# A change to a kernel

A Trainium2 kernel in raw Bass. Each change is traced through the code before it is run; then its result is given, and at the end why.

## The inputs

From the reference program:

~~~python
D_MODEL = 1024
BATCH = 1
SEQ = 256
DEPTH = 1
N_META = 16
CHUNK = 128
PAD_FRONT = CHUNK - N_META
D_MIX = D_MODEL
RET_HEADS = 4
RET_DK = D_MIX // 2 // RET_HEADS
RET_DV = D_MIX // 2 // RET_HEADS
MLSTM_HEADS = 4
MLSTM_DH = D_MIX // 2 // MLSTM_HEADS
CONV_K = 5
N_EXPERTS = 16
EC_CAPACITY = 2
D_FF = 128 * ((8 * D_MODEL // 3 + 127) // 128)
ROPE_BASE = 10000.0
EPS = 1e-6
NEG = -1e30
RET_QK = RET_HEADS * RET_DK
RET_V = RET_HEADS * RET_DV
ML_W = MLSTM_HEADS * MLSTM_DH
N_GATES = 4 * MLSTM_HEADS
PROJ_SIZES = (RET_QK, RET_QK, RET_V, RET_V, ML_W, ML_W, ML_W, ML_W, N_GATES)
PROJ_COLS = sum(PROJ_SIZES)
SPLIT_AT = tuple(int(s) for s in np.cumsum(PROJ_SIZES)[:-1])
DEPTH_2 = 2
N_EVEN = (DEPTH_2 + 1) // 2
N_ODD = DEPTH_2 // 2
NEG_INF = -1e30
Q_BLOCK = 128
FOX_WIDTH = D_MODEL // 2
FOX_HEAD_DIM = 64
FOX_HEADS = FOX_WIDTH // FOX_HEAD_DIM
SC_WIDTH = D_MODEL - FOX_WIDTH
SC_GROUPS = SC_WIDTH // 64
SC_K = 3
LRU_WIDTH = D_MODEL
LRU_BW = 256
RG_CONV_K = 4
def setup_inputs(seed=0):
    out = dict(first_inputs(seed))
    for name, value in second_inputs(seed + 1).items():
        if name != "x":
            out[name + "_2"] = value
    return out
def setup_inputs(seed=0):
    import zlib
    import numpy as np
    out = dict(_drawn_inputs(seed))
    spreads = {}
    factors = {'conv_b': 4.062,
     'g_mix_post_2': 2.719,
     'g_cross_pre_2': 3.533,
     'g_cross_post_2': 3.046,
     'g_ffn_pre_2': 2.792,
     'g_ffn_post_2': 4.259,
     'c_conv_b_2': 4.679,
     'c_b_a_2': 60.135,
     'c_b_i_2': 23.503}
    for name, (base, spread) in spreads.items():
        noise = np.random.default_rng([zlib.crc32(name.encode()), seed]).standard_normal(out[name].shape)
        drawn = base * np.exp(spread * noise) if base else spread * noise
        out[name] = jnp.asarray(drawn.astype(out[name].dtype))
    for name, factor in factors.items():
        out[name] = (out[name] * factor).astype(out[name].dtype)
    return out
~~~

## The kernel

This version passes the check below. Parts that the changes do not touch are left out, as marked.

~~~python
from contextlib import ExitStack
import numpy as np
import concourse.bass as bass
from concourse import mybir
P = 128
F32 = mybir.dt.float32
F32R = mybir.dt.float32r
U32 = mybir.dt.uint32
ALU = mybir.AluOpType
ACT = mybir.ActivationFunctionType
AX = mybir.AxisListType
D = 1024
KT = D // P
# ... lines 14 to 19 left out
EXP = 16
CAP = 2 * T // EXP
DFF = 2816
FT = DFF // P
# ... lines 24 to 27 left out
SLOTS = 11
# ... lines 29 to 31 left out
ESLOTS = 8
DOWN_END = [-(-DFF * (g + 1) // D) for g in range(ESLOTS)]
DOWN_SLOT = [(D * (j + 1) - 1) // DFF for j in range(FT)]
# ... lines 35 to 49 left out
B_A_AT = P * VEC_AT["c_b_a_2"][0] + VEC_AT["c_b_a_2"][1]
LAM_AT = P * VEC_AT["c_lam_2"][0] + VEC_AT["c_lam_2"][1]
# ... lines 52 to 59 stand in the diff
    return 4 * sum(at < e or (at == e and (what == "gate" or stage == "down")) for at, what in KV_STAGES)
def constants():
# ... lines 62 to 64 left out
    c["ident"] = np.eye(P, dtype=f)
# ... lines 66 to 95 left out
def build(nc, t, out):
    with ExitStack() as ctx:
# ... lines 98 to 103 left out
        def S(name):
            if name not in sems:
                sems[name] = ctx.enter_context(nc.semaphore(name))
            return sems[name]
        bank = [ctx.enter_context(nc.psum_tensor(f"bank{i}", [P, 512], F32)) for i in range(8)]
        W = sb("weight_ring", SLOTS * SLOT)
        ident = sb("ident", P)
        ones = sb("ones", P)
# ... lines 112 to 129 left out
        def z(cols, at=None):
            if at is None:
                at = cursor[0]
                cursor[0] += cols
            assert at + cols <= ARENA, (at, cols)
            return Z[:, at:at + cols]
        def tiles(ap, n):
            return ap.rearrange("p (t n) -> p t n", t=n)
# ... lines 138 to 216 left out
        aff = z(TT * EXP, 24896)
        u2 = z(KT * T, 19456)
# ... lines 219 to 229 stand in the diff
        rank = z(TT, 24576)
        o = 21808
# ... lines 232 to 280 left out
        for L in range(2):
# ... lines 282 to 285 left out
            for c in range(FT // 2):
                C_CHUNKS += [(f"gate{L}", c), (f"up{L}", c)]
            C_CHUNKS += [(f"down{L}", c) for c in range(FT // 2)]
        c_index = {key: k for k, key in enumerate(C_CHUNKS)}
        A_USES = [len([k for k in range(NA) if k % CSLOTS == s]) for s in range(SLOTS)]
        B_USES = [(3 * EXP - (s >= PAIRS - 2) if s < PAIRS else 1) if s < ESLOTS else 0 for s in range(SLOTS)]
        LAST_ROWS = (FT - 1) * D
        def landed(s):
            return S(f"ring_landed{s}")
        def pair_landed(eng, e, g, use):
            eng.wait_ge(landed(g), 16 * (A_USES[g] + 3 * e + use - (g >= PAIRS - 2)))
        class Projections:
            def __init__(self):
                self.entries = []
                self.taken = {"act": 0, "dve": 0}
                self.last = {}
# ... lines 302 to 325 left out
        for L in range(2):
# ... lines 327 to 332 left out
            in_projections([(name, L, c) for c in range(FT // 2) for name in ("gate", "up")], ["dve"] * FT, 2 + 3 * L)
# ... lines 334 to 339 left out
        for name, c in C_CHUNKS:
# ... lines 341 to 346 left out
            elif name == "c_gates":
                entry = C["c_gates", 7]
            elif name[:-1] in ("xq", "gate", "up"):
                entry = C[name[:-1], L, c]
            elif (name, c) in OUT_ENDS:
# ... lines 352 to 368 left out
        def chunk_landed(eng, k):
            s = k % CSLOTS
            eng.wait_ge(landed(s), 16 * (A_USES[s] + B_USES[s] + k // CSLOTS + 1))
# ... lines 372 to 377 left out
        def proj_ready(eng, k):
            eng.wait_ge(S("proj_ready"), k + 1)
        SMALL = {"vectors": 1, "pads": 3, "half_bias": 4, "lru_rate": 5, "lru_pads": 6}
        MIX_GATES, MIX_HEADS = KT + 1, KT + 1
        MEM_TOKENS = 64
        def vec_row_load(eng, tile, name, n):
            at = VEC_AT[name][1]
            src = t[name]
            letters = "abc"[:len(src.shape)]
            flat = src if len(src.shape) == 1 else src.rearrange(" ".join(letters) + " -> (" + " ".join(letters) + ")")
# ... lines 388 to 394 stand in the diff
        MLSTM_C = 0.25 * float(P) ** -0.5
        block = ctx.enter_context(nc.Block())
        @block.sync
        def _(sp):
            x, meta = t["x"][0], t["meta_tokens"]
            xt = tiles(xtok, TT)
            sp.dma_start(xt[META:P, 0, :], x[0:P - META, :]).then_inc(S("tokens_landed"), 16)
            sp.dma_start(xt[0:META, 0, :], meta).then_inc(S("tokens_landed"), 16)
# ... lines 403 to 408 left out
            for k, (name, c) in enumerate(A_CHUNKS):
# ... lines 410 to 412 left out
                sp.dma_start(tiles(raw_slot(k), KT), src[:, :, 256 * c:256 * c + 256]).then_inc(landed(k % CSLOTS), 16)
# ... lines 414 to 440 left out
            def expert_slot(s):
                return W[:, s * DFF:(s + 1) * DFF]
            mem = t["mem_2"][0].rearrange("(i p) n -> p i n", p=P)
            def last_a_use(s):
                lo, hi = s * DFF // CSLOT, ((s + 1) * DFF - 1) // CSLOT
                return max(max(k for k in range(NA) if k % CSLOTS == a) for a in range(lo, min(hi, CSLOTS - 1) + 1)) + 1
            def pair_slot(g):
                return W[:, 2 * g * DFF:2 * (g + 1) * DFF]
            def rows_of(name, e):
                return t[name][0][e:e + 1].rearrange("a (p t) n -> p (a t n)", p=P)
            def first_gate_load(s):
                sp.dma_start(expert_slot(s), rows_of("w_gate", 0)[:, s * DFF:(s + 1) * DFF]).then_inc(landed(s), 16)
            def pair_load(name, e, g):
                sp.dma_start(pair_slot(g), rows_of(name, e)[:, 2 * g * DFF:2 * (g + 1) * DFF]).then_inc(landed(g), 16)
# ... lines 455 to 458 left out
            def last_down_load():
                src = rows_of("w_down", EXP - 1)
                at = 2 * (PAIRS - 2) * DFF
                sp.dma_start(W[:, at:at + DFF], src[:, at:at + DFF]).then_inc(landed(PAIRS - 2), 16)
                sp.dma_start(W[:, at + DFF:at + 2 * DFF], src[:, at + DFF:at + 2 * DFF]).then_inc(landed(2 * (PAIRS - 2) + 1), 16)
                g = PAIRS - 1
                sp.wait_ge(S("up_used"), 8 * EXP)
                mid = (ESLOTS - 1) * DFF
                sp.dma_start(W[:, 2 * g * DFF:mid], src[:, 2 * g * DFF:mid]).then_inc(landed(g), 16)
                sp.dma_start(W[:, mid:LAST_ROWS], src[:, mid:LAST_ROWS]).then_inc(landed(ESLOTS - 1), 16)
                sp.dma_start(W[:, LAST_ROWS:FT * D], src[:, LAST_ROWS:FT * D]).then_inc(S("apart_landed"), 16)
            def next_kv_load(e, stage):
                blocks = kv_blocks_through(e, stage)
                if blocks % 8 == 0 and (e, stage) in KV_STAGES and blocks < KV_BLOCKS:
                    sp.wait_ge(S("kv_used"), blocks)
                    kv_load(blocks // 8)
            def rest_of_expert(e):
# ... lines 476 to 482 stand in the diff
                    if e == EXP - 1 and g == PAIRS - 2:
                        last_down_load()
                        break
                    pair_load("w_down", e, g)
            def ahead_load(slot):
                sp.dma_start(ahead[slot - AHEAD_SLOT], rows_of("w_up", 0)[:, slot * DFF:(slot + 1) * DFF])\
                  .then_inc(S("apart_landed"), 16)
            sp.wait_ge(S("proj_ready"), 2 * last_a_use(0))
# ... lines 491 to 503 stand in the diff
            sp.wait_ge(S("norm_sum"), 1)
            ahead_load(AHEAD_SLOT)
            for s in range(2):
# ... lines 507 to 521 stand in the diff
                    sp.wait_ge(S("down_used"), 8 * e - 8 + 2 * g + 2)
                    pair_load("w_gate", e, g)
                rest_of_expert(e)
            def chunk_source(name, c):
# ... lines 526 to 542 left out
                if name == "gate":
                    return gu_w[:, :, col]
                if name == "up":
                    return gu_w[:, :, DFF + 256 * c:DFF + 256 * c + 256]
# ... lines 547 to 556 left out
            for k, (name, c) in enumerate(C_CHUNKS):
                if k < CSLOTS:
                    g = min(g for g in range(ESLOTS) if DOWN_END[g] * D >= (k + 1) * CSLOT)
# ... lines 560 to 563 left out
                sp.dma_start(tiles(raw_slot(k), src.shape[1]), src).then_inc(landed(k % CSLOTS), 16)
# ... lines 565 to 586 left out
        def _(pool):
            pool.wait_ge(landed(0), 16)
# ... lines 589 to 601 left out
            for n in range(H * TT):
# ... lines 603 to 615 left out
                pool.tensor_tensor(blk, blk, ident[0:ROWS[i], 0:ROWS[i]], ALU.add).then_inc(S("pool_mixer"), 1)
# ... lines 617 to 630 left out
            pool.wait_ge(S("utok_ready"), 2 * TT)
            pool.memset(choice_tables, 0.0).then_inc(S("pool_steps"), 1)
            pool.wait_ge(S("pool_steps"), 1)
# ... lines 634 to 640 left out
            last.then_inc(S("pool_steps"), 1)
            for q in range(1, 4):
                pool.wait_ge(S("norm_squares"), KT + q + 1)
                pool.wait_ge(S("pool_steps"), q + 1)
                pool.tensor_tensor(mem_squares[:, 0:512], mem_squares[:, 0:512], mem_squares[:, 512 * q:512 * q + 512], ALU.add)\
                    .then_inc(S("pool_steps"), 1)
            pool.wait_ge(S("pool_steps"), 5)
            pool.tensor_tensor(mem_squares[:, 0:256], mem_squares[:, 0:256], mem_squares[:, 256:512], ALU.add).then_inc(S("pool_steps"), 1)
# ... lines 649 to 651 left out
        def _(pe):
# ... lines 653 to 656 left out
            for n in range(24):
                pe.matmul(bank[7][:, 0:P], ones[:], ones[:], start=True, stop=True)
            pe.wait_ge(S("tokens_landed"), 32)
            for n in range(10):
                pe.matmul(bank[7][:, 0:P], ones[:], ones[:], start=True, stop=True)
            def turn_x(i, j):
                return pe.transpose(bank[i][:, P * j:P * j + ROWS[j]], xnorm[0:ROWS[j], j, P * i:P * i + P],
                                    ident[0:ROWS[j], 0:ROWS[j]])
# ... lines 665 to 672 left out
            for j, n in enumerate(VEC_COUNT):
                last = pe.transpose(bank[7][:, T + P * j:T + P * j + n], vrow[0:n, P * j:P * j + P], ident[0:n, 0:n])
# ... lines 675 to 751 left out
            for n in range(2 * H):
                project_tile(16 + n)
                if n == 4:
                    pe.wait_ge(S("values_taken"), TT)
                    pe.wait_ge(S("gate_rows_ready"), 1)
                    for j in range(TT):
                        last = pe.transpose(bank[4][0:ROWS[j], 8 * j:8 * j + 8], Bb[0:8, P * j:P * j + ROWS[j]], ident[0:8, 0:8])
# ... lines 759 to 771 left out
            def scores(q, k, gate, sem):
                pe.wait_ge(*gate)
# ... lines 774 to 779 left out
            def head_sum(src, dst_bank, sem):
                pe.matmul(bank[dst_bank][:, 0:T], ones[:], src, start=True, stop=True).then_inc(S(sem), 1)
# ... lines 782 to 792 left out
            for n in range(8):
# ... lines 794 to 807 left out
                if d == 0:
                    pe.matmul(bank[3][:, 0:P], ones[:], pt[:, 0, 0:P], start=True, stop=True)
                    last = pe.matmul(bank[3][:, P:T], ones[:], key_sum[:, P:T], start=True, stop=True)
                else:
                    pe.matmul(bank[3][:, 0:P], ones[:], key_sum[:, 0:P], start=True, stop=True)
                    pe.matmul(bank[3][:, P:T], ones[:], pt[:, 2, P:T], start=True, stop=False)
                    last = pe.matmul(bank[3][:, P:2 * P], ones[:], pt[:, 1, P:2 * P], start=False, stop=True)
# ... lines 815 to 822 left out
            def ret_scores(h):
# ... lines 824 to 826 left out
                elif h == 1:
# ... lines 828 to 902 left out
            def rows_of_u(n):
                j, half = n // 2, n % 2
                b = UTOK_BANKS[n]
                for i in range(4):
                    last = pe.transpose(bank[b][0:ROWS[j], P * i:P * i + P], u23[:, 4 * half + i, P * j:P * j + ROWS[j]], ident[:])
                last.then_inc(S("utok_ready"), 1)
            def token_sums():
                for j in range(TT):
                    last = pe.matmul(bank[7][0:ROWS[j], j:j + 1], SQ[:, P * j:P * j + ROWS[j]], ones[:, 0:1],
# ... lines 912 to 923 left out
            token_sums().then_inc(S("norm_sum"), 1)
# ... lines 925 to 930 left out
            for n in range(2 * TT):
                if n == 4:
                    pe.wait_ge(S("aff_ready"), 1)
                    a3 = tiles(aff, TT)
                    for m in range(TT):
                        last = pe.transpose(bank[7][:, P * m:P * m + ROWS[m]], a3[0:ROWS[m], m, 0:1].to_broadcast([ROWS[m], P]),
                                            ident[0:ROWS[m], 0:ROWS[m]])
                    last.then_inc(S("affT_ready"), 1)
                    for m in range(TT):
# ... lines 940 to 958 stand in the diff
                last.then_inc(S("utok_ready"), 1)
            def choice_rows():
                pe.wait_ge(S("choice_steps"), 3)
                for at, src in ((EXP, picked), (0, running)):
                    for j in range(TT):
                        c = 288 + 2 * EXP * j + at
                        last = pe.transpose(bank[5][0:ROWS[j], c:c + EXP], src[0:EXP, P * j:P * j + ROWS[j]], ident[0:EXP, 0:EXP])
# ... lines 966 to 987 left out
            def kv_block(n):
                piece, values, c = n // 8, n // 4 % 2, n % 4
                m3 = tiles(mm[:, 2048 * (piece // 4):2048 * (piece // 4) + 2048], KT)
# ... lines 991 to 997 left out
                for a in range(2):
                    for i in range(2):
                        m = m3[:, 2 * (piece % 4) + i, :]
# ... lines 1001 to 1006 left out
            def rows_to_features():
                for i in range(4):
                    last = pe.transpose(bank[7][:, P * i:P * i + P], xs_tok[:, P * i:P * i + P], ident[:])
                last.then_inc(S("xs_ready"), 1)
            def hidden(e, first_bank, sem, use):
                for s in range(ESLOTS):
                    if use == 2 and s % 4 == 1 and e:
                        if s == 1:
                            pe.wait_ge(S("kv_taken"), kv_blocks_through(e, "gate"))
                        scatter(e, s // 4)
                    if use == 1 and s == 2 and e == 0:
                        pe.wait_ge(S("xs_taken"), 2)
                    w = W[:, s * DFF:(s + 1) * DFF]
                    if e == 0 and use == 1:
                        pe.wait_ge(landed(s), 16 * (A_USES[s] + 1))
                    elif e == 0 and s >= AHEAD_SLOT:
# ... lines 1023 to 1028 stand in the diff
                        pair_landed(pe, e, s // 2, use)
                    w = w.rearrange("p (f j) -> p f j", j=FT)
                    for c, (lo, hi) in enumerate(HCHUNKS):
                        for half in range(2):
                            last = pe.matmul(bank[first_bank + c][MPAD * half:MPAD * half + MPAD, 0:(hi - lo) * HF],
                                             xs3[:, s, :], w[:, lo:hi, HF * half:HF * half + HF],
                                             start=(s == 0), stop=(s == ESLOTS - 1), skip_group_check=True)
# ... lines 1036 to 1041 stand in the diff
                if t == 0:
                    pe.wait_ge(S("y_taken"), e)
                    pe.wait_ge(S("se_ready"), e)
                elif first_bank == 6:
# ... lines 1046 to 1050 left out
            def gather_first():
                pe.wait_ge(S("utok_taken"), 6)
# ... lines 1053 to 1056 left out
            for b in range(2):
                pe.wait_ge(S("rows_taken"), b + 1)
                if b == 1:
                    pe.wait_ge(S("choice_steps"), 1)
# ... lines 1061 to 1078 stand in the diff
                pe.wait_ge(S("hid_ready"), 3 * e + 3)
                for j in range(HF):
                    if j == 8 and e + 1 < EXP:
                        row_slots(e + 1)
                    last = pe.transpose(bank[j // 4][:, P * (j % 4):P * (j % 4) + P], hid3[:, :, j], ident[:])
                    if j % 4 == 3 or j == HF - 1:
# ... lines 1085 to 1091 stand in the diff
                for j in range(FT):
                    if j < HF and j % 4 == 0:
# ... lines 1094 to 1099 stand in the diff
                            pe.wait_ge(landed(DOWN_SLOT[j]), 32)
# ... lines 1101 to 1107 stand in the diff
                                         W[:, j * D + 512 * half:j * D + 512 * half + 512],
                                         start=(j == 0), stop=(j == FT - 1), skip_group_check=True)
                    if j + 1 in DOWN_END:
                        last.then_inc(S("down_used"), 1)
                    if j % 5 == 4 and kv_blocks(e, "down"):
                        if j == 4:
                            pe.wait_ge(S("xs_taken"), e + 3)
                        kv_block(kv_blocks(e, "down")[j // 5])
            for t in range(2):
                scatter(EXP, t, ACC[0] + 2 * t)
            for n in range(18):
                pe.matmul(bank[7][:, 0:P], ident[:], ident[:], start=True, stop=True)
            xh, xl = tiles(x_high, KT), tiles(x_low, KT)
            def to_features(j, t):
                for half in range(2):
                    pe.wait_ge(S("xn_ready"), 4 * j + 2 * t + half + 1)
                    for i in range(4):
                        at = D * t + 512 * half + P * i
                        last = pe.transpose(feature_bank(j, t, half)[:, P * i:P * i + P], YG[:, at:at + P], ident[:])
# ... lines 1127 to 1171 left out
            def turn(j, b, key):
                pe.wait_ge(S("turn_taken"), 2 * j - 2 + b + 1)
                dst = bank[pj.entries[C[key]][0]]
                for half in range(2):
                    for t in range(2):
                        at = 512 * b + 256 * t + P * half
                        last = pe.transpose(dst[:, 256 * half + P * t:256 * half + P * t + P], YG[:, at:at + P], ident[:])
# ... lines 1179 to 1185 left out
            def out_half(key, j, t, half, y, first=False, last=False, used=False, low_ready=None):
# ... lines 1187 to 1199 left out
                elif used:
# ... lines 1201 to 1238 left out
            def fox_transposes(n):
# ... lines 1240 to 1243 left out
                for b in range(3):
                    last = pe.transpose(bank[7][:, P * b:P * b + P], e[:, P * b:P * b + P], ident[:])
# ... lines 1246 to 1455 left out
        def _(act):
# ... lines 1457 to 1466 left out
            act.dma_start(ident[:], t["ident"]).then_inc(S("ident_landed"), 16)
# ... lines 1468 to 1474 left out
            def cast_a_to(end):
                while cast_a[0] < end:
                    k = cast_a[0]
                    act.wait_ge(landed(k % CSLOTS), 16 * (k // CSLOTS + 1))
                    act.activation(high_slot(k), raw_slot(k), ACT.Copy).then_inc(S("weights_high"), 1)
                    cast_a[0] += 1
            act.wait_ge(S("ones_ready"), 1)
            act.wait_ge(S("tokens_landed"), 32)
# ... lines 1483 to 1498 left out
            for i in range(KT):
                act.wait_ge(S("xt_ready"), i + 1)
                act.wait_ge(S("small_ready"), SMALL["vectors"])
                act.activation(mix_high(i), bank[i][:, 0:T], ACT.Copy, scale=vec("mix_norm_g", i)).then_inc(S("mix_high"), 1)
# ... lines 1503 to 1505 left out
            act.activation(gw_high, gw_raw, ACT.Copy).then_inc(S("mix_high"), 1)
# ... lines 1507 to 1533 left out
            def take(k, dst, func=ACT.Copy, scale=1.0, src=None):
# ... lines 1535 to 1538 left out
            def values(dst, first, count):
                d3 = tiles(dst, TT)
                for j in range(TT):
# ... lines 1542 to 1544 left out
                    act.activation(d3[0:ROWS[j], j, :], bank[first + j][0:ROWS[j], :], ACT.Copy).then_inc(S("values_taken"), 1)
            act.wait_ge(S("small_ready"), SMALL["pads"])
            mv_T, mo_T, rq_T, rk_T, rv_T, rg_T = (tiles(x, H) for x in (mvT, moT, rqT, rkT, rvT, rgT))
            for k in range(24):
                if k < 8:
                    take(k, qkp[:, k, PAD:PAD + T])
                elif k < 12:
# ... lines 1552 to 1555 left out
                if 12 <= k < 16:
                    for i in range(2 * k - 24, 2 * k - 22):
                        act.wait_ge(S("xt_ready"), KT + i + 1)
                        act.activation(ht3[:, i, :], bank[6 + i % 2][:, 0:T], ACT.Copy).then_inc(S("stream_taken"), 1)
# ... lines 1560 to 1592 left out
            def hm_square(h):
                act.wait_ge(S("hn_centred"), h + 1)
                act.activation(head_square, hm3[:, h, :], ACT.Square).then_inc(S("hn_squares"), 1)
# ... lines 1596 to 1621 left out
            def ret_take(h):
                act.wait_ge(S("ret_ready"), h + 1)
                act.activation(ret3[:, h, :], bank[3][:, 0:T], ACT.Copy).then_inc(S("ret_taken"), 1)
            def ret_square(h):
                act.wait_ge(S("hn_centred"), H + h + 1)
                act.activation(tiles(ret_squares, H)[:, h, :], ret3[:, h, :], ACT.Square).then_inc(S("hn_squares"), 1)
# ... lines 1628 to 1636 left out
            def head_high(first):
                for n in range(first, first + H):
                    i = H + n if n < H else n - H
                    act.wait_ge(S("y_ready"), n + 1)
                    act.activation(mix_high(i), hm3[:, n, :] if n < H else u3[:, i, :], ACT.Copy).then_inc(S("mix_high"), 1)
# ... lines 1642 to 1661 left out
            for i in range(KT):
                act.wait_ge(S("proj_taken_dve"), i + 1)
                act.activation(SQ[:, T * i:T * i + T], ht3[:, i, :], ACT.Square).then_inc(S("norm_squares"), 1)
                act.activation(u23[:, i, :], ht3[:, i, :], ACT.Copy, scale=vec("ffn_norm_g", i)).then_inc(S("u_ready"), 1)
            act.wait_ge(S("norm_sum"), 1)
# ... lines 1667 to 1679 left out
            for n in range(2 * TT):
                j, half = n // 2, n % 2
                act.wait_ge(S("utok_ready"), n + 1)
# ... lines 1683 to 1692 stand in the diff
                act.wait_ge(S("rows_ready"), count)
                act.activation(xs_tok, bank[6][:], ACT.Copy).then_inc(S("rows_taken"), 1)
            def take_xs(count):
                act.wait_ge(S("xs_ready"), count)
                act.activation(xs.rearrange("p (h i s) -> p h i s", h=2, s=MPAD), bank[7][:].rearrange("p (i h s) -> p h i s", h=2, s=MPAD),
                               ACT.Copy).then_inc(S("xs_taken"), 1)
            act.wait_ge(S("rows_ready"), 1)
            for b in range(2):
                act.activation(xs_tok[:, 256 * b:256 * b + 256], bank[6][:, 256 * b:256 * b + 256], ACT.Copy).then_inc(S("rows_taken"), 1)
            x4 = xs.rearrange("p (h i s) -> p h i s", h=2, s=MPAD)
            for b in range(2):
# ... lines 1704 to 1718 stand in the diff
                    act.activation(th[:, HF * lo:HF * hi], bank[c][:, 0:HF * (hi - lo)], ACT.Tanh, scale=0.5)\
                       .then_inc(S("gate_tanh"), 1)
                log_exp_set()
# ... lines 1722 to 1727 stand in the diff
                if e + 1 < EXP:
                    take_rows(e + 2)
                for b in range(3):
# ... lines 1731 to 1734 left out
                    act.activation(hidT[:, 512 * b:512 * b + n], bank[b][:, 0:n], ACT.Copy).then_inc(S("hidT_taken"), 1)
# ... lines 1736 to 1738 left out
                act.activation(ys, bank[6][:], ACT.Copy).then_inc(S("y_taken"), 1)
# ... lines 1740 to 1742 left out
            def mean_square(j, t, half, src, at):
                s = stat[:, 8 * t + at:8 * t + at + 4]
                junk = SQ[:, 1024 + 512 * half:1536 + 512 * half]
                ins = act.activation(junk, src, ACT.Square, scale=1.0 / 32, accum_out=s[:, half:half + 1])
# ... lines 1747 to 1773 left out
            def take_features(j, t):
                for half in range(2):
                    act.wait_ge(S("feat_ready"), 4 * j + 2 * t + half + 1)
                    act.activation(tiles(x_high, KT)[:, 4 * half:4 * half + 4, P * t:P * t + P],
                                   tiles(feature_bank(j, t, half)[:], 4), ACT.Copy).then_inc(S("hi_ready"), 1)
# ... lines 1779 to 1793 left out
            def cast_weights_to(end):
                while casts[0] < len(split_chunks) and split_chunks[casts[0]] < end:
                    k = split_chunks[casts[0]]
                    chunk_landed(act, k)
                    act.activation(high_slot(k), raw_slot(k), ACT.Copy).then_inc(S("weights_high"), 1)
                    casts[0] += 1
            def take_turned(j, b):
                act.wait_ge(S("turn_ready"), 2 * j - 2 + b + 1)
                act.activation(YG[:, 512 * b:512 * b + 512], acc_bank(j, 0, b)[:], ACT.Copy).then_inc(S("turn_taken"), 1)
            def result_sum(t, half):
# ... lines 1804 to 1806 left out
                act.activation(SQ[:, 1024 + 512 * half:1536 + 512 * half], htok[:, at:at + 512], ACT.Square, scale=1.0 / 32,
# ... lines 1808 to 1811 left out
                else:
# ... lines 1813 to 1815 left out
                    after(act.activation(s[:, 4:5], s[:, 5:6], ACT.Copy, scale=-0.5))
            def both_rates(t):
                s = stat[:, 8 * t:8 * t + 8]
                act.wait_ge(S("x_ready"), 2 * t + 1)
                if t:
                    for half, at in ((0, 2), (1, 7)):
                        act.wait_ge(S("x_ready"), 2 * t + half + 1)
                        ins = act.activation(SQ[:, 1024 + 512 * half:1536 + 512 * half], x2[:, D + 512 * half:D + 512 * half + 512],
                                             ACT.Square, scale=1.0 / 32, accum_out=s[:, at:at + 1])
# ... lines 1825 to 1853 left out
            def conv_high(t):
                act.wait_ge(S("mixed_out"), t // 2 + 1)
                act.activation(y_high[:, 1024 + 256 * t:1536 + 256 * t], fc[:, 256 * t:256 * t + 512], ACT.Copy)\
                   .then_inc(S("value_high"), 1)
            def take_fox_probs(n):
                act.wait_ge(S("pt_ready"), n + 1)
                act.activation(fox_pt[n % 2], bank[7][:, 0:384], ACT.Copy).then_inc(S("pt_taken"), 1)
            fox_softmax(0)
            fox_softmax(1)
            for n in range(8):
# ... lines 1864 to 1871 left out
                if n % 2 == 1:
                    act.wait_ge(S("att_out"), n + 1)
                    tile = n // 2
                    act.activation(y_high[:, 256 * tile:256 * tile + 256], bank[4][:, 0:256], ACT.Copy)\
# ... lines 1876 to 1878 left out
                elif n:
# ... lines 1880 to 1882 left out
            def cross_attention(L):
# ... lines 1884 to 1891 left out
                def take_probs(h):
                    act.wait_ge(S("pt_ready"), n0 + h + 1)
                    act.activation(att_pt[(n0 + h) % 2], bank[6][:], ACT.Copy).then_inc(S("pt_taken"), 1)
                def take_values(h):
                    act.wait_ge(S("att_out"), n0 + h + 1)
                    act.activation(y_high[:, 512 * h:512 * h + 512], bank[7][:], ACT.Copy).then_inc(S("mixed_high"), 1)
# ... lines 1898 to 1925 left out
            def ffn(L):
# ... lines 1927 to 1933 left out
                for k in range(FT // 2):
# ... lines 1935 to 1941 left out
                    act.activation(hidden_high(k), fth[k % 2], ACT.Copy).then_inc(S("value_high"), 1)
# ... lines 1943 to 1971 left out
            def gelu_in(k):
# ... lines 1973 to 1977 left out
                act.activation(lgate[:, 512 * k:512 * k + 512], b[:], ACT.Copy).then_inc(S("proj_taken_act"), 1)
# ... lines 1979 to 1982 left out
            def gelu_high(k):
                act.wait_ge(S("mixed_out"), 2 + k + 1)
                act.activation(y_high[:, 512 * k:512 * k + 512], SQ[:, 512 * k:512 * k + 512], ACT.Copy).then_inc(S("mixed_high"), 1)
# ... lines 1986 to 2031 left out
        def _(dve):
# ... lines 2033 to 2042 left out
            dve.memset(ones[:], 1.0).then_inc(S("ones_ready"), 1)
# ... lines 2044 to 2283 left out
            after(dve.tensor_tensor(logit_rows, ident[:, 0:EXP], ident[:, 32:32 + EXP], ALU.add))
            after(dve.tensor_tensor(logit_rows, logit_rows, ident[:, 64:64 + EXP], ALU.add))
            dve.tensor_tensor(logit_rows, logit_rows, ident[:, 112:112 + EXP], ALU.add)
# ... lines 2287 to 2296 left out
            for i in range(KT):
# ... lines 2298 to 2303 left out
                if i:
                    dve.wait_ge(S("norm_squares"), i + 1)
# ... lines 2306 to 2330 left out
            dve.wait_ge(S("tokens_landed"), MEM_TOKENS)
            row, used = bank[7][:, 0:T], 0
            for j in range(TT):
                r, lo = ROWS[j], P * j
                parts = [(2, ALU.is_equal, lo, lo + r, before[0:r, 0:r]), (1, ALU.is_gt, lo, T, ones[0:r, 0:1].to_broadcast([r, T - lo]))]
                if j:
                    parts.append((0, ALU.is_ge, 0, lo, ones[0:r, 0:1].to_broadcast([r, lo])))
# ... lines 2338 to 2345 left out
            dve.wait_ge(S("pool_steps"), 1)
# ... lines 2347 to 2370 left out
            dve.wait_ge(S("choice_steps"), 4)
            def pick_rows(e):
# ... lines 2373 to 2379 stand in the diff
                    rows = htok[:, 512 * n:512 * n + 512]
                    dve.tensor_tensor(rows, rows, bank[6 + n % 2][:], ALU.add).then_inc(S("scatter_taken"), 1)
# ... lines 2382 to 2390 left out
            for e in range(EXP):
                for n in kv_blocks(e, "gate"):
# ... lines 2393 to 2405 left out
                dve.wait_ge(S("up_used"), 8 * e + 8)
                dve.wait_ge(S("gu_ready"), 3 * e + 3)
                for c, (lo, hi) in enumerate(HCHUNKS):
# ... lines 2409 to 2415 stand in the diff
                        normed = tiles(mm[:, 2048 * L:2048 * L + 2048], KT)
                        for i in range(KT):
                            dve.scalar_tensor_tensor(out=normed[:, i, :], in0=m_T[:, i, :], scalar=mem_gains[:, 8 * L + i:8 * L + i + 1],
                                                     in1=RSTD[:, 0:256], op0=ALU.mult, op1=ALU.mult).then_inc(S("norm_out"), 1)
                for n in kv_blocks(e, "down"):
# ... lines 2421 to 2781 left out
~~~

## The check

Each version is built for the chip and then run in the instruction-level simulator with its race detector on. The run must end, and the outputs must be finite and agree with the reference within bounds. A version can fail by a data race, a semaphore race, a deadlock, NaN or inf, wrong values, a read of memory that it has not written, or a refusal by the build. The simulator fills memory that was never written with NaN and refuses most reads of bytes that still belong to an earlier tile.

## Change 1, to the kernel above

~~~diff
--- before.py
+++ after.py
@@ -52,8 +52,8 @@
 VEC_COUNT = [sum(n for _, n in rows) for rows in VEC_ROWS]
 KV_PIECES = 8
 KV_BLOCKS = 8 * KV_PIECES
-KV_STAGES = [(1, "gate"), (2, "gate"), (3, "gate"), (4, "gate"), (5, "gate"), (5, "down"), (6, "down"), (7, "gate"),
-             (8, "gate"), (8, "down"), (9, "down"), (10, "gate"), (11, "gate"), (12, "gate"), (13, "gate"), (14, "gate")]
+KV_STAGES = [(2, "gate"), (3, "gate"), (4, "gate"), (5, "gate"), (5, "down"), (6, "down"), (7, "gate"),
+             (8, "gate"), (8, "down"), (9, "down"), (10, "gate"), (11, "gate"), (11, "down"), (12, "gate"), (13, "gate"), (14, "gate")]
 def kv_blocks(e, stage):
     return range(4 * KV_STAGES.index((e, stage)), 4 * KV_STAGES.index((e, stage)) + 4) if (e, stage) in KV_STAGES else range(0)
 def kv_blocks_through(e, stage):
@@ -219,11 +219,12 @@
         rate_cols = stat[:, 6:9]
         SLOT_COLS = slice(384, 386)
         PAIRS = ESLOTS // 2
-        AHEAD_SLOT = ESLOTS // 2
-        ahead = [z(DFF, at) for at in (0, 2816, 7680, 13280)]
-        mem_squares = z(KT * 256, 10496)
-        memtok = z(2 * D, 10496)
-        mT = z(KT * 256, 5632)
+        AHEAD_SLOT = ESLOTS - 5
+        ahead = [z(DFF, at) for at in (0, 2816, 10496, 7680, 13312)]
+        late_up = z(DFF, 0)
+        memtok = z(2 * D, 5632)
+        mT = z(KT * 256, 2816)
+        mem_squares = z(KT * 256, 12288)
         before = z(P, 23344)
         compared = z(1088, 23472)
         tallies = z(3 * TT, 24560)
@@ -388,7 +389,7 @@
             eng.dma_start(vrow[at:at + n, tile * P:(tile + 1) * P], flat.rearrange("(r f) -> r f", f=P))\
                .then_inc(S("vec_landed"), 16)
         UTOK_BANKS = [0, 1, 2, 3, 6, 4]
-        STREAM_BANKS = [4, 0, 1, 2]
+        STREAM_BANKS = [0, 1, 2, 3]
         key_sum = rows[0]
         def unit_sum_ready(n):
             return H * TT + 2 * n + 2
@@ -476,7 +477,10 @@
                 next_kv_load(e - 1, "down")
                 for g in range(PAIRS):
                     sp.wait_ge(S("gate_used"), 8 * e + 2 * g + 2)
-                    pair_load("w_up", e, g)
+                    if e == 1 and g == PAIRS - 1:
+                        sp.dma_start(expert_slot(2 * g), rows_of("w_up", e)[:, 2 * g * DFF:(2 * g + 1) * DFF]).then_inc(landed(g), 16)
+                    else:
+                        pair_load("w_up", e, g)
                 next_kv_load(e, "gate")
                 for g in range(PAIRS):
                     sp.wait_ge(S("up_used"), 8 * e + 2 * g + 2)
@@ -491,13 +495,14 @@
             first_gate_load(0)
             sp.wait_ge(S("hm_ready"), H)
             sp.wait_ge(S("r_scores"), H)
-            ahead_load(AHEAD_SLOT + 2)
+            ahead_load(AHEAD_SLOT + 3)
             sp.wait_ge(S("ret_ready"), H)
             sp.dma_start(before, t["before"]).then_inc(S("tokens_landed"), 16)
-            ahead_load(AHEAD_SLOT + 3)
+            ahead_load(AHEAD_SLOT + 4)
             sp.wait_ge(S("y_ready"), 2 * H)
             sp.dma_start(tiles(memtok, 2), mem).then_inc(S("tokens_landed"), 16)
             ahead_load(AHEAD_SLOT + 1)
+            ahead_load(AHEAD_SLOT + 2)
             for s in range(1, ESLOTS):
                 sp.wait_ge(S("proj_ready"), 2 * last_a_use(s))
                 first_gate_load(s)
@@ -507,15 +512,19 @@
                 sp.wait_ge(S("gate_used"), s + 1)
                 sp.dma_start(expert_slot(s), rows_of("w_up", 0)[:, s * DFF:(s + 1) * DFF])\
                   .then_inc(S("half_landed") if s else landed(0), 16)
+            sp.wait_ge(S("gate_used"), 3)
+            sp.dma_start(expert_slot(2), rows_of("w_up", 0)[:, 2 * DFF:3 * DFF]).then_inc(landed(1), 16)
             sp.wait_ge(S("gate_used"), 4)
-            pair_load("w_up", 0, 1)
+            sp.dma_start(expert_slot(3), rows_of("w_down", 0)[:, 3 * DFF:4 * DFF]).then_inc(S("half_landed"), 16)
             for g in range(PAIRS - 2, PAIRS):
                 sp.wait_ge(S("gate_used"), 2 * g + 2)
                 pair_load("w_down", 0, g)
-            for g in range(PAIRS - 2):
-                sp.wait_ge(S("up_used"), 2 * g + 2)
-                pair_load("w_down", 0, g)
+            sp.wait_ge(S("up_used"), 2)
+            pair_load("w_down", 0, 0)
+            sp.wait_ge(S("up_used"), 3)
+            sp.dma_start(expert_slot(2), rows_of("w_down", 0)[:, 2 * DFF:3 * DFF]).then_inc(landed(1), 16)
             sp.wait_ge(S("up_used"), ESLOTS)
+            sp.dma_start(late_up, rows_of("w_up", 1)[:, (ESLOTS - 1) * DFF:ESLOTS * DFF]).then_inc(S("apart_landed"), 16)
             kv_load(0)
             for e in range(1, EXP):
                 for g in range(PAIRS):
@@ -940,19 +949,20 @@
                         last = pe.transpose(bank[5][0:EXP, P * m:P * m + ROWS[m]], a3[0:ROWS[m], m, :], ident[0:ROWS[m], 0:ROWS[m]])
                     last.then_inc(S("affT_ready"), 1)
                 rows_of_u(n)
-            pe.wait_ge(S("tokens_landed"), MEM_TOKENS)
             m3 = memtok.rearrange("p (j f t) -> p j t f", j=2, t=KT)
-            for b in range(4):
-                pe.wait_ge(S("utok_taken"), b + 1)
+            def memory_features(b):
+                if b == 0:
+                    pe.wait_ge(S("tokens_landed"), MEM_TOKENS)
+                else:
+                    pe.wait_ge(S("utok_taken"), 10 + b)
                 for i in range(2):
                     for j in range(2):
-                        last = pe.transpose(bank[b][:, 256 * i + P * j:256 * i + P * j + P],
-                                            m3[:, j, 2 * b + i, :], ident[:])
+                        last = pe.transpose(bank[7][:, 256 * i + P * j:256 * i + P * j + P], m3[:, j, 2 * b + i, :], ident[:])
                 last.then_inc(S("utok_ready"), 1)
             ht3 = tiles(hT[:], KT)
             for n in range(4):
                 t, half = n // 2, n % 2
-                pe.wait_ge(S("utok_taken"), 6 + n)
+                pe.wait_ge(S("utok_taken"), n + 1)
                 for i in range(4):
                     at = META + P * t
                     last = pe.transpose(bank[STREAM_BANKS[n]][:, P * i:P * i + P], ht3[:, 4 * half + i, at:at + P], ident[:])
@@ -1023,6 +1033,9 @@
                         if s == AHEAD_SLOT:
                             pe.wait_ge(S("apart_landed"), 16 * (ESLOTS - AHEAD_SLOT))
                         w = ahead[s - AHEAD_SLOT]
+                    elif e == 1 and use == 2 and s == ESLOTS - 1:
+                        pe.wait_ge(S("apart_landed"), 16 * (ESLOTS - AHEAD_SLOT + 1))
+                        w = late_up
                     elif e == 0 and s == 1:
                         pe.wait_ge(S("half_landed"), 16)
                     elif s % 2 == 0:
@@ -1036,6 +1049,8 @@
                     last.then_inc(S(sem), 1)
                     if e == 0 and use == 1 and s == 4:
                         choice_rows()
+                    if e == 1 and use == 1 and s % 2 == 0:
+                        memory_features(s // 2)
                     if use == 1 and s % 2 == 0 and kv_blocks(e, "gate"):
                         kv_block(kv_blocks(e, "gate")[s // 2])
             def scatter(e, t, first_bank=6):
@@ -1061,18 +1076,20 @@
                 for i in range(2):
                     last = pe.transpose(bank[7 - 2 * b][:, P * i:P * i + P], xs_tok[:, P * (2 * b + i):P * (2 * b + i) + P], ident[:])
                 last.then_inc(S("xs_ready"), 1)
-            pe.wait_ge(S("utok_taken"), 14)
+            pe.wait_ge(S("utok_taken"), 10)
             hid3 = th.rearrange("p (f j) -> p f j", j=HF)
             for e in range(EXP):
                 pe.wait_ge(S("xs_taken"), e + 2 if e else 1)
                 hidden(e, 0, "gate_used", 1)
                 if e == 0:
-                    pe.wait_ge(S("pool_steps"), 6)
+                    pe.wait_ge(S("pool_steps"), 2)
                     row_slots(0)
-                    pe.matmul(bank[7][:, 0:256], ones[:], mem_squares[:, 0:256], start=True, stop=True).then_inc(S("norm_sum"), 1)
                     pe.wait_ge(S("choice_steps"), 4)
                 hidden(e, 3, "up_used", 2)
                 pe.wait_ge(S("scatter_taken"), 4 * e)
+                if e == 1:
+                    pe.wait_ge(S("pool_steps"), 6)
+                    pe.matmul(bank[7][:, 0:256], ones[:], mem_squares[:, 0:256], start=True, stop=True).then_inc(S("norm_sum"), 1)
                 if e + 1 < EXP:
                     pe.wait_ge(S("ste_ready"), TT * (e + 2))
                     gather()
@@ -1085,7 +1102,7 @@
                         last.then_inc(S("hidT_ready"), 1)
                 if e + 1 < EXP:
                     pe.wait_ge(S("rows_taken"), e + 3)
-                    if e == 0:
+                    if e == 1:
                         pe.wait_ge(S("norm_rstd"), 1)
                     rows_to_features()
                 pairs = 0
@@ -1094,6 +1111,8 @@
                         pe.wait_ge(S("hidT_taken"), 3 * e + j // 4 + 1)
                     while pairs <= DOWN_SLOT[j] // 2:
                         pair_landed(pe, e, pairs, 3)
+                        if e == 0 and pairs == 1:
+                            pe.wait_ge(S("half_landed"), 32)
                         pairs += 1
                     if e == EXP - 1:
                         if DOWN_SLOT[j] == 2 * (PAIRS - 2) + 1:
@@ -1101,7 +1120,7 @@
                         if DOWN_SLOT[j] == ESLOTS - 1:
                             pe.wait_ge(landed(ESLOTS - 1), 32)
                         if j == FT - 1:
-                            pe.wait_ge(S("apart_landed"), 16 * (ESLOTS - AHEAD_SLOT + 1))
+                            pe.wait_ge(S("apart_landed"), 16 * (ESLOTS - AHEAD_SLOT + 2))
                     at = P * (j % HF) + MPAD * (j // HF)
                     for half in range(2):
                         last = pe.matmul(bank[6][MPAD * half:MPAD * half + MPAD, :], hidT[:, at:at + MPAD],
@@ -1683,10 +1702,7 @@
                 act.activation(tiles(ut3[0:ROWS[j], j, :], KT)[:, :, MPAD * half:MPAD * half + MPAD],
                                bank[UTOK_BANKS[n]][0:ROWS[j], :].rearrange("p (m t) -> p t m", t=KT), ACT.Copy,
                                scale=rate_cols[0:ROWS[j], j:j + 1]).then_inc(S("utok_taken"), 1)
-            for b in range(4):
-                act.wait_ge(S("utok_ready"), 6 + b + 1)
-                act.activation(mT[:, 512 * b:512 * b + 512], bank[b][:], ACT.Copy).then_inc(S("utok_taken"), 1)
-            act.wait_ge(S("utok_ready"), 14)
+            act.wait_ge(S("utok_ready"), 10)
             for n in range(4):
                 act.activation(htok[:, 512 * n:512 * n + 512], bank[STREAM_BANKS[n]][:], ACT.Copy).then_inc(S("utok_taken"), 1)
             def take_rows(count):
@@ -1704,15 +1720,21 @@
                 act.wait_ge(S("xs_ready"), b + 1)
                 act.activation(x4[:, :, 2 * b:2 * b + 2, :], bank[7 - 2 * b][:, 0:256].rearrange("p (i h s) -> p h i s", h=2, s=MPAD),
                                ACT.Copy).then_inc(S("xs_taken"), 1)
-            act.wait_ge(S("utok_taken"), 10)
-            m_T, m_sq = tiles(mT, KT), tiles(mem_squares, KT)
-            for q in range(4):
-                act.activation(m_sq[:, 2 * q:2 * q + 2, :], m_T[:, 2 * q:2 * q + 2, :], ACT.Square).then_inc(S("norm_squares"), 1)
+            def memory_taken():
+                for b in range(4):
+                    act.wait_ge(S("utok_ready"), 10 + b + 1)
+                    act.activation(mT[:, 512 * b:512 * b + 512], bank[7][:], ACT.Copy).then_inc(S("utok_taken"), 1)
+                act.wait_ge(S("utok_taken"), 14)
+                m_T, m_sq = tiles(mT, KT), tiles(mem_squares, KT)
+                for q in range(4):
+                    act.activation(m_sq[:, 2 * q:2 * q + 2, :], m_T[:, 2 * q:2 * q + 2, :], ACT.Square).then_inc(S("norm_squares"), 1)
             def take_slots(e):
                 if e:
                     act.wait_ge(S("se_ready"), e)
                 act.activation(chosen, bank[2 if e else 6][:, SLOT_COLS], ACT.Copy).then_inc(S("slots_taken"), 1)
             for e in range(EXP):
+                if e == 1:
+                    memory_taken()
                 exp_tanh_set()
                 act.wait_ge(S("gate_used"), 8 * e + 8)
                 for c, (lo, hi) in enumerate(HCHUNKS):
@@ -1722,6 +1744,7 @@
                 if e == 0:
                     act.wait_ge(S("hidT_ready"), 1)
                     take_slots(0)
+                if e == 1:
                     act.wait_ge(S("norm_sum"), 2)
                     after(act.activation(RSTD[:, 0:256], bank[7][:, 0:256], ACT.Ln, bias=eps, scale=1.0 / D))
                     act.activation(RSTD[:, 0:256], RSTD[:, 0:256], ACT.Exp, scale=-0.5).then_inc(S("norm_rstd"), 1)
@@ -2373,7 +2396,7 @@
                 for j in range(TT):
                     dve.tensor_scalar(ste3[:, j, 0:CAP], iota_row[:, 1:CAP + 1], c3[:, j, e:e + 1], c3[:, j, EXP + e:EXP + e + 1],
                                       ALU.is_equal, ALU.mult).then_inc(S("ste_ready"), 1)
-            dve.wait_ge(S("utok_taken"), 14)
+            dve.wait_ge(S("utok_taken"), 10)
             def scatter_add(e):
                 for n in range(4):
                     dve.wait_ge(S("scatter_ready"), 4 * e - 4 + n + 1)
@@ -2409,7 +2432,7 @@
                     v = th[:, HF * lo:HF * hi]
                     dve.scalar_tensor_tensor(out=v, in0=v, scalar=0.5, in1=bank[3 + c][:, 0:HF * (hi - lo)], op0=ALU.mult, op1=ALU.mult)\
                        .then_inc(S("hid_ready"), 1)
-                if e == 0:
+                if e == 1:
                     dve.wait_ge(S("norm_rstd"), 1)
                     m_T = tiles(mT, KT)
                     for L in range(2):
~~~

### Trace

**Step 1. Hunks.**
- KV_STAGES: (1,"gate") dropped, (11,"down") added. Still 16 stages of 4 blocks.
- Arena: AHEAD_SLOT 4→3, five `ahead` tiles, new `late_up` at 0; `memtok` 5632, `mT` 2816, `mem_squares` 12288.
- STREAM_BANKS becomes [0,1,2,3].
- rest_of_expert(1): the last `w_up` pair loads only slot 6.
- Sync: ahead loads renumbered and one added. Expert 0's up slot 2 loads alone on landed(1), its down slot 3 on `half_landed`, its down slot 2 on landed(1). `late_up` goes on `apart_landed`.
- PE: memory transposes move to expert 1's gate pass in bank 7; stream waits become n+1.
- hidden: `late_up` branch and the memory_features call.
- PE expert loop: utok_taken 10, pool_steps 2 then 6, norm_sum and norm_rstd in expert 1; extra `half_landed` 32 wait; the constant in the final `apart_landed` wait goes from 1 to 2.
- ACT: memory copies and squares at the start of e=1; Ln/Exp moved there too.
- DVE: utok_taken 10; memory normalisation at e=1.

**Step 2. KV stages.** Sixteen stages give blocks 0..63. kv_blocks_through(1,"gate") is now 0, where the old list gave 4. So the line `pe.wait_ge(S("kv_taken"), kv_blocks_through(e, "gate"))` waits for nothing at e=1. This returns in step 8.

**Step 3. Arena.** `ahead` covers [0,2816), [2816,5632), [10496,13312), [7680,10496) and [13312,16128), for up slots 3..7. `memtok` is [5632,7680), clear of all five. `mT` [2816,4864) lies on slot 4's tile, and `mem_squares` [12288,14336) lies on those of slots 5 and 7. Could ACT overwrite weights still being read? ACT first waits utok_ready 11, which PE gives inside hidden(1, use 1), after all of hidden(0, use 2). PE matmuls complete in order, so those reads are finished. `late_up` [0,2816) is loaded after up_used 8, when slot 3's tile is used up. The earlier owners of [5632,7680), [12544,13312) and [16096,16128) are in omitted lines, so that is left undecided.

**Step 4. Stream banks and counts.** UTOK_BANKS begins 0,1,2,3, and the stream transpose into bank n waits utok_taken n+1, so that bank has been read. Ready counts are 6+4=10 and taken counts 6+4=10. PE and DVE wait for 10. The memory blocks add 11..14; block b=1 waits utok_taken 11, b=3 waits 13. These close.

**Step 5. Ring counts for expert 0.** landed(0): gate A+1, up slot 0 A+2, down pair A+3. landed(1): gate slot 1 A+1, up slot 2 A+2, down slot 2 A+3. pair_landed(e=0, g=1) asks A+2 for use 2 and A+3 for use 3. landed(2) and landed(3) receive gate then down, A+2, matching the minus one. Up slot 2 is issued after gate_used 3, so PE has already passed the A+1 wait; down slot 2 is issued after up_used 3, past the A+2 wait. For expert 1, g=3 still gets one increment of 16, and slot 7 comes from `late_up` at apart_landed 96 (five ahead loads make 80). The final wait is 112. PE passes 80 at s=3 before up_used 8, so `late_up` cannot help to fill 80.

**Step 6. `half_landed`.** There are two increments now:
- up slot 1, issued after `gate_used` 2, `.then_inc(S("half_landed") if s else landed(0), 16)`;
- down slot 3, issued after `gate_used` 4, `.then_inc(S("half_landed"), 16)`.

The waits are 16 at up s=1 (`elif e == 0 and s == 1: pe.wait_ge(S("half_landed"), 16)`) and 32 in the down pass. Does anything hold the second DMA until the wait for 16 has passed? Between them Sync waits gate_used 3, then 4. All are given in hidden(0, use 1). PE reaches the wait for 16 only in hidden(0, use 2), after gate_used 8 and choice_steps 4. So both DMAs may be in flight, or both landed, before PE looks.

Each DMA raises the count by ones from up to 16 engines. The Trainium skill's DMA page says completion is not FIFO per issuing engine, and that two DMAs in flight on one semaphore can pass a wait for the first one's total with the second one's increments. With, say, 12 increments from slot 1 and 4 from slot 3's down rows, PE passes 16 and reads W[:, 2816:5632] while part of it is still gate rows or in transit. Issue order on one queue does not repair this. The wait for 32 is sound, since it asks for the full sum.

**Step 7. Is another guard on slot 1's bytes present?** At up s=0 PE waits pair_landed(0,0,2) on landed(0), which tells only of slot 0's DMA. At s=1 the elif chain reaches the `half_landed` wait alone. Nothing else covers slot 1 before the matmul. The old code had one increment on this semaphore, so its wait for 16 was exact. The finding stands.

**Step 8. Bank 7 in expert 1.** memory_features(3) writes bank 7 after s=6 of the gate pass, and ACT reads it with `mT[:, 512 * b:512 * b + 512], bank[7][:]`. PE goes on to s=7, up s=0, then scatter(1,0) at up s=1. DVE's `bank[6 + n % 2]` shows that scatter writes banks 6 and 7. The waits seen are kv_taken 0 (step 2), y_taken 1 and se_ready 1. y_taken 1 is given by ACT in its e=0 trip, before memory_taken. By the order of take_slots, se_ready 1 appears to concern expert 0's slots. The landed waits involve only Sync and PE. No printed wait asks utok_taken 14 before the scatter. A PE write against the ACT read of the same bank therefore looks unordered. Lines 1046 to 1050 are left out and might hold a wait, so this is slightly less firm than step 6.

**Step 9. Pool and norm chain.** pool_steps reaches 2 after the choice tables, which row_slots(0) awaits; 3..6 follow norm_squares from ACT at e=1. PE awaits 6 only after hidden(1, use 2). ACT's copies need only PE's gate pass, and then ACT waits norm_sum 2, so no cycle shows. The sum enters bank 7 after scatter_taken 4, and rows_to_features waits norm_rstd 1 before overwriting it. DVE normalises from `mT` after norm_rstd. These close.

**Step 10. Weighing.** Two faults remain. The earlier one in the program is `half_landed`: in expert 0's up pass, a wait for 16 that two unordered DMA increments can meet, with no dependence on omitted lines. The second is the bank 7 conflict in expert 1. Space, shapes and totals give no reason for a refusal or a hang. The forecast is a semaphore race on `half_landed`, with the bank 7 data race as the alternative report.

Verdict before the run: it fails with a semaphore race (chance of passing: 6 in 100).

### Result

The version failed with a semaphore race.

~~~text
SemaphoreRace: PE (I-2498) waits for semaphore $132 half_landed >= 16, which can be met by SP (I-161) (incremented it to 16) and also by SP (I-165) (incremented it to 32): on hardware the wait may pass after either.
~~~

## Trying a fix

Step 6 found this: PE's wait for `half_landed` >= 16 wants I-161, up slot 1, but I-165, down slot 3, can fill the count. Issuing I-165 after `up_used` 2 orders it behind that wait. Step 8's missing bank 7 wait is mended too.

~~~diff
--- before.py
+++ after.py
@@ -515,10 +515,9 @@
             sp.wait_ge(S("gate_used"), 3)
             sp.dma_start(expert_slot(2), rows_of("w_up", 0)[:, 2 * DFF:3 * DFF]).then_inc(landed(1), 16)
-            sp.wait_ge(S("gate_used"), 4)
-            sp.dma_start(expert_slot(3), rows_of("w_down", 0)[:, 3 * DFF:4 * DFF]).then_inc(S("half_landed"), 16)
             for g in range(PAIRS - 2, PAIRS):
                 sp.wait_ge(S("gate_used"), 2 * g + 2)
                 pair_load("w_down", 0, g)
             sp.wait_ge(S("up_used"), 2)
+            sp.dma_start(expert_slot(3), rows_of("w_down", 0)[:, 3 * DFF:4 * DFF]).then_inc(S("half_landed"), 16)
             pair_load("w_down", 0, 0)
             sp.wait_ge(S("up_used"), 3)
@@ -1024,4 +1023,6 @@
                         if s == 1:
                             pe.wait_ge(S("kv_taken"), kv_blocks_through(e, "gate"))
+                            if e == 1:
+                                pe.wait_ge(S("utok_taken"), 14)
                         scatter(e, s // 4)
                     if use == 1 and s == 2 and e == 0:
~~~

PE gives `up_used` 2 only after its wait for 16, so the second increment is ordered behind it, and 32 stays the full sum. Slot 3's gate rows are spent by `gate_used` 8. No semaphore is added. The wait for `utok_taken` 14 needs only copies whose transposes were already issued. The remaining risk is an arena overlap with owners in left-out lines, or another fault hidden so far. Chance of passing: 80 in 100.

The patched version passed the check.

The pass confirms that no reported fault remains with both hunks in. It does not prove the `utok_taken` 14 wait, which was not tested alone and answers a step resting on left-out lines; the patched version was not run on a chip. The patch cures the race but gives up issuing down slot 3 during the gate pass. `landed(3)`, whose gate wait PE has passed by `gate_used` 4, could carry that early load with adjusted counts, if PE then waits for the sum of it and the down pair already on that semaphore.

## Why change 1 failed

The deciding rule is the Trainium skill's DMA page: completion is not FIFO per issuing engine, so two DMAs in flight on one semaphore can jointly fill the first one's total. For DMAs on one semaphore, an increment that a wait does not count is safe only when ordered after that wait or after the increments it counted. Before the change, up slot 1 was the only load on `half_landed`, so 16 was exact. A chip could multiply by slot 1 bytes not yet landed, which is real harm (not run).

The trace in hindsight. The forecast was right. Step 6 decided it, and its points hold: issues at `gate_used` 2 and 4, the wait for 16 only after `gate_used` 8, the wait for 32 sound. Step 7 rightly found no other guard on slot 1. Step 8's second fault, scatter overwriting bank 7 while ACT may still copy it into `mT`, was never reported by a run, so it is likely rather than shown; the patched version adds `pe.wait_ge(S("utok_taken"), 14)` for e == 1 before that scatter. Step 8 rested on left-out lines inside scatter and on a guess about `se_ready`. Step 3 left the earlier arena owners open; the patched version keeps that layout, and it passed in the simulator.

To carry over. When a split load adds a second DMA to an existing semaphore, check that, before the second DMA can be issued, either the waiter has passed the first threshold or the first DMA's full increment has been waited for; otherwise issue it later, give it another semaphore or wait only for the full sum.
